# Sliding-window attention: all four head groups moved to the DMA-transpose path, with their steps re-interleaved among the projections

A Trainium2 kernel in Tile, reviewed for correctness before it was run.

## The reference

~~~python
import jax, jax.numpy as jnp
from jax import lax
import numpy as np
D_MODEL = 2048
BATCH = 1
SEQ = 256
DEPTH = 2
RMS_EPS = 1e-5
HEAD_DIM = 64
SWA_Q_HEADS = (D_MODEL // 2) // HEAD_DIM
SWA_GQA_RATIO = 4
SWA_KV_HEADS = SWA_Q_HEADS // SWA_GQA_RATIO
SWA_GROUP = SWA_Q_HEADS // SWA_KV_HEADS
WINDOW = 128
BLOCK = 128
MLSTM_HEADS = 4
MLSTM_V_DIM = (D_MODEL // 2) // MLSTM_HEADS
MLSTM_QK_DIM = MLSTM_V_DIM // 2
MLSTM_CHUNK = 128
GATE_SOFTCAP = 15.0
FOX_HEAD_DIM = 128
FOX_HEADS = D_MODEL // FOX_HEAD_DIM
FOX_BLOCK = 128
FFN_HIDDEN = -(-(8 * D_MODEL) // (3 * 256)) * 256
EVEN_SIZES = (SWA_Q_HEADS * HEAD_DIM, SWA_KV_HEADS * HEAD_DIM, SWA_KV_HEADS * HEAD_DIM,
              MLSTM_HEADS * MLSTM_QK_DIM, MLSTM_HEADS * MLSTM_QK_DIM,
              MLSTM_HEADS * MLSTM_V_DIM, MLSTM_HEADS * MLSTM_V_DIM,
              MLSTM_HEADS, MLSTM_HEADS)
EVEN_IN = sum(EVEN_SIZES)
EVEN_MIX = SWA_Q_HEADS * HEAD_DIM + MLSTM_HEADS * MLSTM_V_DIM
FOX_SIZES = (FOX_HEADS * FOX_HEAD_DIM, FOX_HEADS * FOX_HEAD_DIM, FOX_HEADS * FOX_HEAD_DIM, FOX_HEADS)
FOX_IN = sum(FOX_SIZES)
FOX_MIX = FOX_HEADS * FOX_HEAD_DIM
kernel_name = "hybrid_swa_mlstm_fox_trunk"
def rms_norm(x, g):
    xf = x.astype(jnp.float32)
    y = xf * lax.rsqrt(jnp.mean(xf * xf, axis=-1, keepdims=True) + RMS_EPS)
    return (y * g.astype(jnp.float32)).astype(x.dtype)
def split_cols(t, sizes):
    out, start = [], 0
    for s in sizes:
        out.append(t[..., start:start + s])
        start += s
    return out
def softcap(t):
    return GATE_SOFTCAP * jnp.tanh(t / GATE_SOFTCAP)
def alibi_slopes(n):
    return 2.0 ** (-8.0 * jnp.arange(1, n + 1, dtype=jnp.float32) / n)
def sliding_window_attention(q, k, v, sinks):
    B, S = q.shape[0], q.shape[1]
    nb = S // BLOCK
    qb = q.reshape(B, nb, BLOCK, SWA_KV_HEADS, SWA_GROUP, HEAD_DIM)
    def band(t):
        tb = t.reshape(B, nb, BLOCK, SWA_KV_HEADS, HEAD_DIM)
        prev = jnp.concatenate([jnp.zeros_like(tb[:, :1]), tb[:, :-1]], axis=1)
        return jnp.concatenate([prev, tb], axis=2)
    kb, vb = band(k), band(v)
    qi = jnp.arange(BLOCK)[:, None] + BLOCK
    kj = jnp.arange(2 * BLOCK)[None, :]
    dist = qi - kj
    key_abs = (jnp.arange(nb)[:, None, None] - 1) * BLOCK + kj
    valid = (dist >= 0) & (dist < WINDOW) & (key_abs >= 0)
    slopes = alibi_slopes(SWA_Q_HEADS).reshape(SWA_KV_HEADS, SWA_GROUP, 1, 1)
    scores = jnp.einsum('bnqhgd,bnkhd->bnhgqk', qb, kb,
                        preferred_element_type=jnp.float32) * (HEAD_DIM ** -0.5)
    scores = scores - slopes * dist.astype(jnp.float32)
    scores = jnp.where(valid[:, None, None], scores, -jnp.inf)
    sink = sinks.astype(jnp.float32).reshape(SWA_KV_HEADS, SWA_GROUP, 1, 1)
    m = jnp.maximum(jnp.max(scores, axis=-1, keepdims=True), sink)
    p = jnp.exp(scores - m)
    probs = p / (jnp.sum(p, axis=-1, keepdims=True) + jnp.exp(sink - m))
    out = jnp.einsum('bnhgqk,bnkhd->bnqhgd', probs.astype(v.dtype), vb)
    return out.reshape(B, S, SWA_Q_HEADS * HEAD_DIM)
def mlstm_chunkwise(q, k, v, i_pre, f_pre):
    B, S = q.shape[0], q.shape[1]
    L = MLSTM_CHUNK
    nc = S // L
    H = MLSTM_HEADS
    f32 = jnp.float32
    def chunks(t):
        return jnp.transpose(t.reshape(B, nc, L, H, -1), (0, 3, 1, 2, 4)).astype(f32)
    def gchunks(t):
        return jnp.transpose(t.reshape(B, nc, L, H), (0, 3, 1, 2))
    qc = chunks(q) * (MLSTM_QK_DIM ** -0.5)
    kc, vc = chunks(k), chunks(v)
    log_i = gchunks(i_pre)
    log_f = jax.nn.log_sigmoid(gchunks(f_pre))
    b = jnp.cumsum(log_f, axis=-1)
    b_last = b[..., -1]
    a = b_last[..., None] - b + log_i
    a_max = jnp.max(a, axis=-1)
    w = jnp.exp(a - a_max[..., None])
    dC = jnp.einsum('bhcl,bhcld,bhcle->bhcde', w, kc, vc)
    dn = jnp.einsum('bhcl,bhcld->bhcd', w, kc)
    def step(carry, xs):
        C, n, m = carry
        dC_c, dn_c, bl, am = xs
        m_new = jnp.maximum(bl + m, am)
        decay = jnp.exp(bl + m - m_new)
        scale = jnp.exp(am - m_new)
        C_new = decay[..., None, None] * C + scale[..., None, None] * dC_c
        n_new = decay[..., None] * n + scale[..., None] * dn_c
        return (C_new, n_new, m_new), (C, n, m)
    init = (jnp.zeros((B, H, MLSTM_QK_DIM, MLSTM_V_DIM), f32),
            jnp.zeros((B, H, MLSTM_QK_DIM), f32),
            jnp.zeros((B, H), f32))
    xs = (jnp.moveaxis(dC, 2, 0), jnp.moveaxis(dn, 2, 0),
          jnp.moveaxis(b_last, 2, 0), jnp.moveaxis(a_max, 2, 0))
    _, (C_prev, n_prev, m_prev) = lax.scan(step, init, xs)
    C_prev = jnp.moveaxis(C_prev, 0, 2)
    n_prev = jnp.moveaxis(n_prev, 0, 2)
    m_prev = jnp.moveaxis(m_prev, 0, 2)
    causal = jnp.tril(jnp.ones((L, L), dtype=bool))
    log_D = b[..., :, None] - b[..., None, :] + log_i[..., None, :]
    log_D = jnp.where(causal, log_D, -jnp.inf)
    g = b + m_prev[..., None]
    m_t = jnp.maximum(g, jnp.max(log_D, axis=-1))
    D = jnp.exp(log_D - m_t[..., None])
    inter = jnp.exp(g - m_t)
    qk = jnp.einsum('bhctd,bhcsd->bhcts', qc, kc) * D
    num = jnp.einsum('bhcts,bhcse->bhcte', qk, vc) + \
        inter[..., None] * jnp.einsum('bhctd,bhcde->bhcte', qc, C_prev)
    den = jnp.sum(qk, axis=-1) + inter * jnp.einsum('bhctd,bhcd->bhct', qc, n_prev)
    h = num / jnp.maximum(jnp.abs(den), jnp.exp(-m_t))[..., None]
    return jnp.transpose(h, (0, 2, 3, 1, 4)).reshape(B, S, H, MLSTM_V_DIM)
def swa_mlstm_mixer(xn, w_in, w_out, sinks, b_i, b_f, head_gain):
    B, S = xn.shape[0], xn.shape[1]
    proj = xn @ w_in
    q_s, k_s, v_s, q_m, k_m, v_m, o_m, i_m, f_m = split_cols(proj, EVEN_SIZES)
    attn = sliding_window_attention(q_s.reshape(B, S, SWA_Q_HEADS, HEAD_DIM),
                                    k_s.reshape(B, S, SWA_KV_HEADS, HEAD_DIM),
                                    v_s.reshape(B, S, SWA_KV_HEADS, HEAD_DIM), sinks)
    i_pre = softcap(i_m.astype(jnp.float32) + b_i.astype(jnp.float32))
    f_pre = softcap(f_m.astype(jnp.float32) + b_f.astype(jnp.float32))
    h = mlstm_chunkwise(q_m.reshape(B, S, MLSTM_HEADS, MLSTM_QK_DIM),
                        k_m.reshape(B, S, MLSTM_HEADS, MLSTM_QK_DIM),
                        v_m.reshape(B, S, MLSTM_HEADS, MLSTM_V_DIM), i_pre, f_pre)
    h = rms_norm(h, head_gain.reshape(MLSTM_HEADS, MLSTM_V_DIM))
    o = jax.nn.sigmoid(o_m.astype(jnp.float32)).reshape(B, S, MLSTM_HEADS, MLSTM_V_DIM)
    mem = (o * h).astype(xn.dtype).reshape(B, S, MLSTM_HEADS * MLSTM_V_DIM)
    return jnp.concatenate([attn.astype(xn.dtype), mem], axis=-1) @ w_out
def forgetting_attention_mixer(xn, w_in, b_f, w_out):
    B, S = xn.shape[0], xn.shape[1]
    nb = S // FOX_BLOCK
    proj = xn @ w_in
    q, k, v, f = split_cols(proj, FOX_SIZES)
    to_heads = lambda t: jnp.transpose(t.reshape(B, S, FOX_HEADS, FOX_HEAD_DIM), (0, 2, 1, 3))
    q, k, v = to_heads(q), to_heads(k), to_heads(v)
    log_f = jax.nn.log_sigmoid(f.astype(jnp.float32) + b_f.astype(jnp.float32))
    c = jnp.transpose(jnp.cumsum(log_f, axis=1), (0, 2, 1))
    q_blocks = jnp.moveaxis(q.reshape(B, FOX_HEADS, nb, FOX_BLOCK, FOX_HEAD_DIM), 2, 0)
    c_blocks = jnp.moveaxis(c.reshape(B, FOX_HEADS, nb, FOX_BLOCK), 2, 0)
    pos_blocks = jnp.arange(S).reshape(nb, FOX_BLOCK)
    k_pos = jnp.arange(S)
    scale = FOX_HEAD_DIM ** -0.5
    def one_block(args):
        qb, cb, pb = args
        s = jnp.einsum('bhqd,bhkd->bhqk', qb, k, preferred_element_type=jnp.float32) * scale
        s = s + cb[..., None] - c[:, :, None, :]
        s = jnp.where(pb[:, None] >= k_pos[None, :], s, -jnp.inf)
        p = jax.nn.softmax(s, axis=-1)
        return jnp.einsum('bhqk,bhkd->bhqd', p.astype(v.dtype), v)
    out = lax.map(one_block, (q_blocks, c_blocks, pos_blocks))
    out = jnp.transpose(out, (1, 0, 3, 2, 4)).reshape(B, S, FOX_MIX)
    return out @ w_out
def swiglu(xn, w_gate, w_up, w_down):
    return (jax.nn.silu(xn @ w_gate) * (xn @ w_up)) @ w_down
def setup_inputs(seed: int = 0) -> dict:
    key = jax.random.key(seed)
    ks = jax.random.split(key, 18)
    f32 = jnp.float32
    n_even = (DEPTH + 1) // 2
    n_odd = DEPTH // 2
    nrm = lambda k, shape, s: s * jax.random.normal(k, shape, f32)
    return {
        'x': nrm(ks[0], (BATCH, SEQ, D_MODEL), 1.0),
        'norm_mix': 1.0 + nrm(ks[1], (DEPTH, D_MODEL), 0.02),
        'norm_ffn': 1.0 + nrm(ks[2], (DEPTH, D_MODEL), 0.02),
        'norm_final': 1.0 + nrm(ks[3], (D_MODEL,), 0.02),
        'w_in_even': nrm(ks[4], (n_even, D_MODEL, EVEN_IN), D_MODEL ** -0.5),
        'w_out_even': nrm(ks[5], (n_even, EVEN_MIX, D_MODEL), EVEN_MIX ** -0.5),
        'swa_sinks': nrm(ks[6], (n_even, SWA_Q_HEADS), 0.5),
        'mlstm_b_i': nrm(ks[7], (n_even, MLSTM_HEADS), 0.1),
        'mlstm_b_f': jax.random.uniform(ks[8], (n_even, MLSTM_HEADS), f32, 3.0, 6.0),
        'mlstm_head_gain': 1.0 + nrm(ks[9], (n_even, MLSTM_HEADS * MLSTM_V_DIM), 0.02),
        'w_in_odd': nrm(ks[10], (n_odd, D_MODEL, FOX_IN), D_MODEL ** -0.5),
        'fox_b_f': jax.random.uniform(ks[11], (n_odd, FOX_HEADS), f32, 1.0, 4.0),
        'w_out_odd': nrm(ks[12], (n_odd, FOX_MIX, D_MODEL), FOX_MIX ** -0.5),
        'w_gate': nrm(ks[13], (DEPTH, D_MODEL, FFN_HIDDEN), D_MODEL ** -0.5),
        'w_up': nrm(ks[14], (DEPTH, D_MODEL, FFN_HIDDEN), D_MODEL ** -0.5),
        'w_down': nrm(ks[15], (DEPTH, FFN_HIDDEN, D_MODEL), FFN_HIDDEN ** -0.5),
    }
def reference(x, norm_mix, norm_ffn, norm_final, w_in_even, w_out_even, swa_sinks,
              mlstm_b_i, mlstm_b_f, mlstm_head_gain, w_in_odd, fox_b_f, w_out_odd,
              w_gate, w_up, w_down):
    h = x
    for layer in range(DEPTH):
        j = layer // 2
        xn = rms_norm(h, norm_mix[layer])
        if layer % 2 == 0:
            mix = swa_mlstm_mixer(xn, w_in_even[j], w_out_even[j], swa_sinks[j],
                                  mlstm_b_i[j], mlstm_b_f[j], mlstm_head_gain[j])
        else:
            mix = forgetting_attention_mixer(xn, w_in_odd[j], fox_b_f[j], w_out_odd[j])
        h = h + mix.astype(h.dtype)
        h = h + swiglu(rms_norm(h, norm_ffn[layer]), w_gate[layer], w_up[layer], w_down[layer])
    return rms_norm(h, norm_final)
_drawn_inputs = setup_inputs
def setup_inputs(seed=0):
    import zlib
    import numpy as np
    out = dict(_drawn_inputs(seed))
    spreads = {}
    factors = {'norm_ffn': 2.854,
     'norm_final': 8.649,
     'swa_sinks': 2.866,
     'mlstm_b_i': 64.0,
     'mlstm_head_gain': 6.388}
    for name, (base, spread) in spreads.items():
        noise = np.random.default_rng([zlib.crc32(name.encode()), seed]).standard_normal(out[name].shape)
        drawn = base * np.exp(spread * noise) if base else spread * noise
        out[name] = __import__('jax').numpy.asarray(drawn.astype(out[name].dtype))
    for name, factor in factors.items():
        out[name] = (out[name] * factor).astype(out[name].dtype)
    return out
~~~

## The kernel before

This version passed the check below.

Parts that the change does not touch are left out, as marked.

~~~python
from contextlib import ExitStack
import concourse.bass as bass
import concourse.tile as tile
from concourse import mybir
from concourse._compat import with_exitstack
F32 = mybir.dt.float32
BF16 = mybir.dt.bfloat16
F32R = mybir.dt.float32r
U16 = mybir.dt.uint16
AF = mybir.ActivationFunctionType
ALU = mybir.AluOpType
AX = mybir.AxisListType.X
PSUM = bass.MemoryType.PSUM
DRAM = bass.MemoryType.DRAM
P = 128
D = 2048
S = 256
NT = S // P
KT = D // P
FF = 5632
NB = 512
CK = 2
EPS = 1e-5
NEG = -1.0e30
SWA_H, HD, KVH = 16, 64, 4
ML_H, QK, VD = 4, 128, 256
FOX_H, FD = 16, 128
OFF_QS, OFF_KS = 0, 1024
OFF_QM, OFF_KM, OFF_VM, OFF_OM = 1536, 2048, 2560, 3584
CAP = 15.0
FILL = 16
WARM = 12
ORDER = ((0, 0), (0, 1), (1, 2), (0, 3), (1, 4), (0, 5), (1, 6), (0, 7))
DOWN = {
# ... lines 35 to 37 left out
DOWN_END = ((0, 0), (0, 1), (1, 2), (0, 3), (0, 5), (1, 4), (0, 6), (0, 7))
QK_ORDER = ((0, 0), (0, 1), (1, 2), (0, 4), (1, 3), (0, 5), (1, 6), (0, 7))
V_AT = 8
TURN_QK = (0, 1, 2, 3)
SCORES_AT = -1
HEAD_STEPS = ((0, 1), (0, 2), (0, 1, 3), (2, 1), (0, 3), (1, 2), (2, 3))
TURN_AT = (1, 2, 3, 5)
TURN_DOWN = (2, 3, 4, 6)
MID = 6
MID_DOWN = (4, 5, 5)
RAWS = 4
PARTS = (0, 3, 7, 11)
PASS = ((0, 1, 2, 3), (4, 5, 6), (7, 8, 9, 10))
DOWN_TURNED = ((0, 0), (0, 1), (1, 2), (0, 3), (1, 6), (0, 7), (1, 4), (0, 5))
# ... lines 52 to 74 left out
):
    nc = tc.nc
    sp_ = ctx.enter_context(tc.tile_pool(name="split", bufs=1))
    xh = sp_.tile([P, KT, S], F32R, name="xh")
    xl = sp_.tile([P, KT, S], F32R, name="xl")
    mh = sp_.tile([P, KT, S], F32R, name="mh")
    ml = sp_.tile([P, KT, S], F32R, name="ml")
    wp = ctx.enter_context(tc.tile_pool(name="wp", bufs=6))
    wr = ctx.enter_context(tc.tile_pool(name="wr", bufs=4))
    cp = ctx.enter_context(tc.tile_pool(name="cp", bufs=1))
    sm = ctx.enter_context(tc.tile_pool(name="sm", bufs=2))
    fill = ctx.enter_context(tc.tile_pool(name="fill", bufs=1)).tile([P, FILL], F32, name="fill")
    nc.gpsimd.memset(fill[:, 0:8], 0.0)
    pa = ctx.enter_context(tc.tile_pool(name="pa", bufs=4, space=PSUM))
    pm = ctx.enter_context(tc.tile_pool(name="pm", bufs=4, space=PSUM))
    dp = ctx.enter_context(tc.tile_pool(name="dp", bufs=1, space=DRAM))
    warm = cp.tile([P, 1], F32, name="warm")
# ... lines 92 to 94 left out
    gp = early.enter_context(tc.tile_pool(name="gp", bufs=1))
    xc = gp.tile([P, KT, S], F32, name="xc")
    gT = cp.tile([P, 4 * KT], F32, name="gT")
# ... lines 98 to 101 left out
    def load_raw(w, k0, c0, n, pool=wr, bufs=4):
        raw = pool.tile([P, CK, NB], F32, tag="raw", name="raw", bufs=bufs)
# ... lines 104 to 108 left out
    h = cp.tile([P, NT, D], F32, name="h")
# ... lines 110 to 112 left out
    def load_first(k0):
        raw = wr.tile([P, CK, NB], F32, tag="raw", name="raw", bufs=4)
# ... lines 115 to 125 left out
    ones = cp.tile([P, P], F32, name="ones")
    nc.gpsimd.memset(ones, 1.0)
    pw = pm.tile([P, 4, P], F32, tag="pm", name="pw")
    for i in range(WARM):
        nc.tensor.matmul(pw[:, i % 4, :], ones, ones, start=True, stop=True)
    ident = cp.tile([P, P], F32, name="ident")
# ... lines 132 to 135 left out
    upper = cp.tile([P, P], F32, name="upper")
# ... lines 137 to 139 left out
    mhalf = cp.tile([P, 8], F32, name="mhalf")
    nc.gpsimd.memset(mhalf, -0.5)
    bias_g = cp.tile([P, 8], F32, name="bias_g")
    sink = cp.tile([P, SWA_H], F32, name="sink")
    bias_f = cp.tile([P, FOX_H], F32, name="bias_f")
# ... lines 145 to 160 left out
    def split_chunk(raw, n, parts=1):
        hi = wp.tile([P, CK, NB], F32R, tag="hi", name="hi")
        lo = wp.tile([P, CK, NB], F32R, tag="lo", name="lo")
# ... lines 164 to 176 left out
    def new_acc():
        return [pa.tile([P, NB], F32, tag="acc", name="acc") for _ in range(NT)]
    def run_due(todo, step):
        while todo and todo[0][0] <= step:
            with tc.issue_after(latest[0].ins):
                todo.pop(0)[1]()
    def gemm(acc, lhs, w, c0, n, k_from, k_to, k_all, skew=1, halves=None):
        k0 = k_from
        while k0 < k_to:
# ... lines 186 to 190 left out
            order = [(i, t, acc[t], 0, n, 0) for i, t in order]
            if last and halves:
                head = [it for it in order if it[1] < NT - 1]
                end = [it[0] for it in order if it[1] == NT - 1]
# ... lines 195 to 197 left out
            for i, t, bank_, c0_, c1_, begins in order:
# ... lines 199 to 202 left out
                o = bank_[:, 0 : c1_ - c0_]
                ends = k == k_all - 1 or bool(halves and t == NT - 1 and not last and k == k_all - skew * CK - 1)
                nc.tensor.matmul(o, ah[:, ts], hi, start=(k == begins), stop=False)
                nc.tensor.matmul(o, ah[:, ts], lo, start=False, stop=False)
                last_mm[0] = nc.tensor.matmul(o, al[:, ts], hi, start=False, stop=ends)
            k0 += len(chunks) * CK
    def x_of(k):
        return xh[:, k, :], xl[:, k, :]
    def m_of(k):
        return mh[:, k, :], ml[:, k, :]
    def project(w, c0, n):
        acc = new_acc()
        gemm(acc, x_of, w, c0, n, 0, KT, KT)
        return acc
    sums = {}
    def square_sum(key, n):
        if n == 0:
            sums[key] = sm.tile([P, NT, 4], F32, tag="ss", name="ss")
        for t in range(NT):
            junk = sm.tile([P, NB], BF16, tag="junk", name="junk", bufs=1)
# ... lines 223 to 225 left out
    def rstd(key):
        tot = sm.tile([P, NT], F32, tag="tot", name="tot")
        nc.vector.reduce_sum(tot, sums[key], axis=AX)
        nc.vector.tensor_scalar(tot, tot, 1.0 / D, EPS, op0=ALU.mult, op1=ALU.add)
        r = sm.tile([P, NT], F32, tag="r", name="r")
        last_pow[0] = nc.gpsimd.tensor_tensor(out=r, in0=tot, in1=mhalf[:, 0:NT], op=ALU.pow)
        return r
    def sums_of(room, sh, sl, copies, full=None):
        if full is None:
            full = room.tmp([P, 2, NT, P], "full")
            copies(full.rearrange("p i t q -> p i (t q)"))
# ... lines 237 to 248 left out
    def join_planes(cb, turned):
        for b in range(2):
            one = turned[b] if len(turned) == 2 else turned[0][:, 8 * b : 8 * b + 8, :]
            nc.scalar.copy(
                cb[:, :, b].rearrange("p (k t q) -> p k t q", k=4, t=NT), one.rearrange("p (t k) q -> p k t q", t=NT)
            )
    def turn_scaled(room, idx, n, extra=None):
        hu = h[:, :, n * NB : (n + 1) * NB].bitcast(U16).rearrange("p t (n b) -> p t n b", b=2)
        flat, turned, ct = room.turn_tiles(n % 2)
        for b in range(2):
            nc.scalar.copy(flat[:, b, :].rearrange("p (t n) -> p t n", t=NT), hu[:, :, :, b])
        def start():
            with tc.issue_after(load[0].ins):
                turn_planes(turned, flat)
        def join():
# ... lines 264 to 273 left out
            for half in range(2):
                pair = 2 * n + half
                if extra is None or pair not in mixed_of(ORDER):
                    continue
                m = mixed_of(ORDER).index(pair)
# ... lines 279 to 284 left out
    def split_plain(dst_h, dst_l, src):
        last_split[0] = nc.scalar.copy(dst_h, src)
        nc.vector.tensor_tensor(out=dst_l, in0=src, in1=dst_h.bitcast(F32), op=ALU.subtract)
    def add_out(acc, n):
# ... lines 289 to 291 left out
    def transpose_many(dst, srcs, ps=(pm, "pm")):
        m = len(srcs)
        pt = ps[0].tile([P, 4, P], F32, tag=ps[1], name="ptm")
# ... lines 295 to 297 left out
    def attention(sp, q_of, k_of, v_of, dv, scale, bias0, bias1, k_tile, sinks=None, negc=None, s=None, ps=((pm, "pm"), (pm, "pm")), flats=None):
        if s is None:
            whole = sp.tile([P, 4, 3 * P], F32, tag="s", name="s", bufs=2)
            s = [whole[:, a:4:2, :] for a in range(2)]
        for half in range(2):
            hs = slice(half, 4, 2)
            p0 = ps[half][0].tile([P, 2, P], F32, tag=ps[half][1], name="p0")
# ... lines 305 to 310 left out
            p1 = ps[half][0].tile([P, 2, S], F32, tag=ps[half][1], name="p1")
# ... lines 312 to 318 left out
        mx = sm.tile([P, NT, 4], F32, tag="mx", name="mx")
# ... lines 320 to 322 left out
        neg = sm.tile([P, NT, 4], F32, tag="neg", name="neg")
        den = sm.tile([P, NT, 4], F32, tag="den", name="den")
        if sinks is not None:
            sk = sinks[:, None, :].broadcast_to([P, NT, 4])
            nc.vector.tensor_tensor(out=mx, in0=mx, in1=sk, op=ALU.max)
            nc.vector.tensor_scalar(neg, mx, -1.0, None, op0=ALU.mult)
# ... lines 329 to 339 left out
        if sinks is not None:
            es = sm.tile([P, NT, 4], F32, tag="es", name="es")
            nc.vector.tensor_tensor(out=es, in0=neg, in1=sk, op=ALU.add)
            nc.scalar.activation(es, es, AF.Exp)
            nc.vector.tensor_tensor(out=den, in0=den, in1=es, op=ALU.add)
        rec = sm.tile([P, NT, 4], F32, tag="rec", name="rec")
        nc.vector.reciprocal(rec, den)
        for b in range(NT):
            for j in range(4):
                e = s[j % 2][:, j // 2, parts[b]]
                last_mul[0] = nc.vector.tensor_scalar(e, e, rec[:, b, j : j + 1], None, op0=ALU.mult)
        if sinks is None:
            t01 = sp.tile([P, 6, S], F32, tag="t01", name="t01", bufs=1)
        if flats:
            n = 6 * P
            fu = [f[:, 0:n].bitcast(U16) for f in flats]
            at = t01.rearrange("p g s -> p (g s)") if sinks is None else whole.rearrange("p j n -> p (j n)")
            tu = at.bitcast(U16).rearrange("p (h i q) -> p h i q", h=2, q=P)
            for half in range(2):
                su = s[half].bitcast(U16).rearrange("p j (n b) -> p j n b", b=2)
                for b in range(2):
                    to = fu[half][:, b * n : (b + 1) * n].rearrange("p (j n) -> p j n", j=2)
                    if sinks is None:
                        nc.scalar.copy(to, su[:, :, :, b])
                    else:
                        nc.scalar.copy(to, su[:, :, :, b])
            yield
            with tc.issue_after(load[0].ins):
                for half in range(2):
                    nc.sync.dma_start_transpose(tu[:, half, :, :], fu[half])
            yield
            for half in range(2):
                cb = fu[half].rearrange("p (n b) -> p n b", b=2)
                for b in range(2):
                    nc.scalar.copy(cb[:, :, b].rearrange("p (i q) -> p i q", q=P), tu[:, half, 6 * b : 6 * b + 6, :])
            joined = [f[:, 0:n].rearrange("p (j n) -> p j n", j=2) for f in flats]
            yield
            per = P // dv
            pool, tag = (pa, "acc") if sinks is None else (pm, "pm")
            for q in range(0, 4 // per, 2):
                po = pool.tile([P, 2, S], F32, tag=tag, name="po")
                for i in range(2):
                    for u in range(per):
                        j = (q + i) * per + u
                        o, e = po[u * dv : (u + 1) * dv, i, :], joined[j % 2][:, j // 2, :]
                        nc.tensor.matmul(o, v_of(j, 0), e[:, 0:S], start=True, stop=False)
                        nc.tensor.matmul(o[:, P:S], v_of(j, 1), e[:, S : 3 * P], start=False, stop=True)
                ks = slice(k_tile + q, k_tile + q + 2)
                split_plain(mh[:, ks, :], ml[:, ks, :], po)
            return
        yield
        if sinks is None:
            t0, t1 = t01[:, 0:4, :], t01[:, 4:6, :].rearrange("p a (j q) -> p (a j) q", q=P)
        else:
            t0 = sp.tile([P, 4, S], F32, tag="t0", name="t0", bufs=1)
            t1 = sp.tile([P, 4, P], F32, tag="t1", name="t1", bufs=1)
        for half in range(2):
            pt = pm.tile([P, 2, S], F32, tag="pm", name="pp")
            for jj in range(2):
                j = 2 * half + jj
                for b in range(NT):
                    nc.tensor.transpose(pt[:, jj, b * P : (b + 1) * P], s[j % 2][:, j // 2, b * P : (b + 1) * P], ident)
            nc.scalar.copy(t0[:, 2 * half : 2 * half + 2, :], pt)
        pt = pm.tile([P, 4, P], F32, tag="pm", name="pp1")
        for j in range(4):
            nc.tensor.transpose(pt[:, j, :], s[j % 2][:, j // 2, 2 * P : 3 * P], ident)
        nc.vector.tensor_copy(t1, pt)
        def pv(po, j):
            nc.tensor.matmul(po, v_of(j, 0), t0[:, j, :], start=True, stop=False)
            nc.tensor.matmul(po[:, P : 2 * P], v_of(j, 1), t1[:, j, :], start=False, stop=True)
        yield
        per = P // dv
        for q in range(0, 4 // per, 2):
            po = pm.tile([P, 2, S], F32, tag="pm", name="po")
            for i in range(2):
                for u in range(per):
                    pv(po[u * dv : (u + 1) * dv, i, :], (q + i) * per + u)
            ks = slice(k_tile + q, k_tile + q + 2)
            split_plain(mh[:, ks, :], ml[:, ks, :], po)
    def run_next(pending):
# ... lines 420 to 422 left out
    def out_proj(w, idx, key, extra, room, begun=None, lead=0):
        last = KT - 4
        pending = []
        if lead:
            second = [new_acc() for _ in range(2)]
            gemm(second[0], m_of, w, 2 * NB, NB, 0, lead, KT)
        for n0 in (0, 2):
            if n0 == 0 and begun:
                accs = begun
            else:
                accs = second if lead else [new_acc() for _ in range(2)]
            for i in range(2):
                if n0:
                    for k0 in range(0, last, 4):
                        if i or k0 >= lead:
                            gemm(accs[i], m_of, w, (n0 + i) * NB, NB, k0, k0 + 4, KT)
                        if (k0 or lead) if i else k0 >= lead:
                            run_next(pending)
                gemm(accs[i], m_of, w, (n0 + i) * NB, NB, last, KT, KT)
                add_out(accs[i], n0 + i)
                pending += turn_scaled(room, idx, n0 + i, extra)
# ... lines 444 to 451 left out
    def bank(par, name):
        return pm.tile([P, NB], F32, tag="pm", name=name) if par else pa.tile([P, NB], F32, tag="acc", name=name)
    class Room:
        def __init__(self, pool, raws=RAWS, two=None):
            self.pool, self.raws, self.two_ = pool, raws, two
        def raw(self, m, w, k0, c0):
            if self.two_ and m == 0:
                return load_raw(w, k0, c0, NB)
            return load_raw(w, k0, c0, NB, self.pool, self.raws)
        def t4(self):
            return self.pool.tile([P, 2, NB], F32, tag="t4", name="t4", bufs=1)
        def two(self):
            if self.two_:
                self.two_.append(self.two_.pop(0))
                if self.two_[-1] is None:
                    return [wp.tile([P, CK, NB], F32R, tag=tag, name=tag) for tag in ("hi", "lo")]
                return self.two_[-1]
            return [self.pool.tile([P, 2, NB], F32R, tag=tag, name=tag, bufs=2) for tag in ("ht", "lt")]
        def c(self):
            return self.pool.tile([P, 4, NB], F32, tag="c", name="c", bufs=1)
        def tmp(self, shape, name):
            return self.pool.tile(shape, F32, tag="tmp", name=name, bufs=2)
        def turn_tiles(self, odd):
            if odd:
                a, b, ct = (self.pool.tile([P, 2 * NB], F32, tag="raw", name="turn", bufs=self.raws) for _ in range(3))
# ... lines 477 to 481 left out
            turned = [self.pool.tile([P, 8, P], U16, tag="tmp", name="turned", bufs=2) for _ in range(2)]
            return flat, turned, c[:, 0:2, :].rearrange("p a n -> p (a n)")
    class Inside(Room):
        def __init__(self, pool, raws, two, at):
            super().__init__(pool, raws, two)
            self.at, self.turn = at, 0
        def t4(self):
            return self.at[:, 1, 0 : 2 * NB].rearrange("p (a n) -> p a n", a=2)
        def c(self):
            return self.at[:, 0, :].rearrange("p (a n) -> p a n", a=4)
        def tmp(self, shape, name):
            self.turn = 1 - self.turn
            v = self.at[:, 1, (2 + self.turn) * NB : (3 + self.turn) * NB]
            if len(shape) == 2:
                return v
# ... lines 497 to 507 left out
    def pair_group(room, par, lhs, sums, mats, order, todo=(), row=lambda k: k, late=None):
# ... lines 509 to 511 left out
        kinds = [kind for kind, _ in order]
        t0, t1 = slice(0, P), slice(P, 2 * P)
        for pos, (kind, pair) in enumerate(order):
            k0 = 2 * pair
            if not kind:
                last = pos == len(order) - 1
                walk = [(i, t) for i in range(CK) for t in range(NT)]
                if last:
                    walk.sort(key=lambda it: it[1])
                for m, (w, c0) in enumerate(mats):
                    hi, lo = load_chunk(w, row(k0), c0, NB)
                    run_due(todo, pos)
                    for i, t in walk:
                        ah, al = lhs(k0 + i)
                        ts = slice(t * P, (t + 1) * P)
                        three(
                            plain[m][t], ah[:, ts], al[:, ts], hi[:, i, :], lo[:, i, :],
                            pos == 0 and i == 0, last and i == CK - 1,
                        )
                continue
            first, last = 1 not in kinds[:pos], 1 not in kinds[pos + 1 :]
            if first:
                prods = [bank(1 - par, "prod") for _ in range(4)]
            ra, rb = (room.raw(m, w, row(k0), c0) for m, (w, c0) in enumerate(mats))
            with ExitStack() as held:
                if first and late:
                    held.enter_context(tc.issue_after(late.ins))
                hg, lg = split_chunk(ra, NB)
# ... lines 540 to 543 left out
                hu = wp.tile([P, CK, NB], F32R, tag="hi", name="hi")
                lu = wp.tile([P, CK, NB], F32R, tag="lo", name="lo")
# ... lines 546 to 548 left out
            ht, lt = [], []
            for two in (t4, rb):
                hs, ls = room.two()
                split_plain(hs, ls, two)
                ht += [hs[:, 0, :], hs[:, 1, :]]
                lt += [ls[:, 0, :], ls[:, 1, :]]
            sh, sl = sums(pair)
            xa, la = lhs(k0)
            xb, lb = lhs(k0 + 1)
            three(prods[0], xa[:, t0], la[:, t0], hg[:, 0, :], lg[:, 0, :], first, last)
            three(plain[0][0], xb[:, t0], lb[:, t0], hg[:, 1, :], lg[:, 1, :], False, False)
            three(plain[1][0], sh[:, 3, :], sl[:, 3, :], hu[:, 1, :], lu[:, 1, :], False, False)
            three(prods[1], sh[:, 0, :], sl[:, 0, :], ht[0], lt[0], first, last)
# ... lines 562 to 572 left out
    def ffn(layer, fp, room, pending, sx, sd, key, idx_next=None, key_next=None, finish=None, then=None):
# ... lines 574 to 579 left out
        for part, (g0, g1) in enumerate(zip(PARTS, PARTS[1:])):
# ... lines 581 to 583 left out
            for g in PASS[part]:
# ... lines 585 to 600 left out
                turned = [fp.tile([P, 8, P], U16, tag="tmp", name="turned") for _ in range(2)]
# ... lines 602 to 626 left out
            def close(acc, n):
                if not end:
                    add_out(acc, n)
                elif idx_next is None:
                    finish(acc, n, gf)
                else:
# ... lines 633 to 638 left out
            for n0 in (0, 2):
                if end and idx_next is None and n0 == 2:
                    for n in (2, 3):
                        acc = new_acc()
                        halves = [pm.tile([P, NB // 2], F32, tag="pm", name="half") for _ in range(2)] if n == 3 else None
                        gemm(acc, m_of, wd, n * NB, NB, 0, nk, nk, skew=3 if n == 3 else 1, halves=halves)
                        if halves:
                            finish(acc, n, gf, halves)
# ... lines 647 to 649 left out
                plain, c = pair_group(
# ... lines 651 to 654 left out
                    [(wd, n0 * NB), (wd, (n0 + 1) * NB)],
                    DOWN_END if end and n0 == 2 else order,
                    todo + list(zip(TURN_DOWN, pending[0::2] + pending[1::2])),
                    row=lambda k, nk=nk, by=4 * (part == 1): (k + by) % nk,
# ... lines 659 to 662 left out
                if end and idx_next is None:
                    gf = [fp.tile([P, CK, NB], F32, tag="raw", name="gf", bufs=RAWS) for _ in range(2)]
# ... lines 665 to 677 left out
    def close_layer(layer, w_out, idx, key, begun=None, **rest):
        with tc.tile_pool(name=f"fp{layer}", bufs=2) as fp:
            nd = max(len(mixed_of(o)) for o in DOWN.values())
            sd = [fp.tile([P, nd, 4, P], F32R, name=f"sd{i}", bufs=1) for i in range(2)]
# ... lines 682 to 686 left out
    def fold(plain, c, scales):
        for m in range(2):
            for t in range(NT):
                o, f = c[:, 2 * m + t, :], scales[m][:, t : t + 1]
                nc.scalar.mul(o, o, f)
                nc.vector.scalar_tensor_tensor(out=o, in0=plain[m][t], scalar=f, in1=o, op0=ALU.mult, op1=ALU.add)
    acc0 = new_acc()
    for k0, k1 in ((0, 2), (2, 4), (4, 6), (6, 8), (8, 12), (12, 16)):
        with ExitStack() as order:
# ... lines 696 to 699 left out
        for k in range(k0, k1):
# ... lines 701 to 703 left out
            )
        gemm(acc0, x_of, wi, OFF_KS, NB, k0, k1, KT)
        if k0 == 8:
            with tc.issue_after(load[0].ins):
                nc.sync.dma_start(xc[:, 12:16, :], xt[:, 12:16, :])
    early.close()
    acc1 = new_acc()
    for n in range(4):
        gemm(acc1, x_of, wi, OFF_QS, NB, 4 * n, 4 * n + 4, KT)
        if n == 3:
            with tc.issue_after(load[0].ins):
# ... lines 715 to 719 left out
    with tc.tile_pool(name="ev", bufs=1) as ev:
        dist = ev.tile([P, S], F32, name="dist")
# ... lines 722 to 728 left out
        gain = ev.tile([P, ML_H * VD], F32, name="gain")
        with tc.issue_after(last_pow[0].ins):
            nc.gpsimd.dma_start(gain, mlstm_head_gain[0].partition_broadcast(P))
        def natural(sp, acc, n, name, scale=r):
            t_ = sp.tile([P, NT, n], F32, tag=name, name=name)
# ... lines 734 to 736 left out
        og = ev.tile([P, NT, ML_H * VD], F32, name="og")
# ... lines 738 to 742 left out
        with tc.tile_pool(name="sw", bufs=1) as sw:
            nk = KVH * HD
            kd = sw.tile([P, NT, KVH, 2, HD], F32, name="kd")
            vs = sw.tile([P, NT, nk], F32, name="vs")
# ... lines 747 to 753 left out
            ks = sw.tile([P, KVH, S], F32, name="ks")
            def turned(dst, src):
                whole = dst.rearrange("p g s -> p (g s)").bitcast(U16)
                flat = whole.rearrange("p (b n) -> p b n", b=2)
                su = src.bitcast(U16)
                for b in range(2):
                    nc.scalar.copy(flat[:, b, :], su.rearrange("p (n b) -> p n b", b=2)[:, :, b])
                room_ = su.rearrange("p (b i q) -> p b i q", b=2, q=P)
                with tc.issue_after(load[0].ins):
                    turn_planes([room_[:, b, :, :] for b in range(2)], flat)
                cb = whole.rearrange("p (n b) -> p n b", b=2)
                for b in range(2):
                    nc.scalar.copy(
                        cb[:, :, b].rearrange("p (g t q) -> p g t q", g=4, t=NT),
                        room_[:, b, :, :].rearrange("p (t g) q -> p g t q", t=NT),
                    )
                return dst
            turned(ks, kd.rearrange("p t g a d -> p (t g a d)"))
            def queries(qn):
                return turned(sw.tile([P, 4, S], F32, tag="qt", name="qt", bufs=1), qn.rearrange("p t n -> p (t n)"))
            def flats_of(g):
                if g not in (1,):
                    return None
                at = (h[:, 0, 0 : 2 * NB], h[:, 0, 2 * NB : 4 * NB]) if g % 2 else (h[:, 1, 0 : 2 * NB], h[:, 1, 2 * NB : 4 * NB])
                return at
            def swa(g, qall):
                qt = qall[:, (g % 2) * 2 : (g % 2) * 2 + 2, :]
                bias = sw.tile([P, 4, S], F32, tag="alibi", name="bias", bufs=2)
                for j in range(4):
                    slope = 2.0 ** (-8.0 * (4 * g + j + 1) / SWA_H)
                    nc.gpsimd.tensor_scalar(bias[:, j, :], dist, -slope, 1.0, op0=ALU.mult, op1=ALU.mult)
                def half_of(j):
                    return slice((j % 2) * HD, (j % 2 + 1) * HD)
                yield from attention(
# ... lines 788 to 795 left out
                    2 * g,
                    sinks=sink[:, 4 * g : 4 * g + 4],
                    flats=flats_of(g),
                )
            qn = natural(sw, acc1, NB, "qn")
            qall = queries(qn)
            zero, one = swa(0, qall), swa(1, qall)
            next(zero)
            next(one)
            qacc = new_acc()
            gemm(qacc, x_of, wi, OFF_QS + NB, NB, 0, 8, KT)
            gemm(qacc, x_of, wi, OFF_QS + NB, NB, 8, 12, KT)
            next(one)
            gemm(qacc, x_of, wi, OFF_QS + NB, NB, 12, KT, KT)
            next(zero)
            next(zero, None)
            qn = natural(sw, qacc, NB, "qn")
            qall = queries(qn)
            tacc, oacc = new_acc(), new_acc()
            c_t, c_o = OFF_OM + 768, OFF_OM + NB
            gemm(tacc, x_of, wi, c_t, 264, 0, 4, KT)
            next(one)
            next(one, None)
            two, three_ = swa(2, qall), swa(3, qall)
            next(two)
            next(three_)
            gemm(tacc, x_of, wi, c_t, 264, 4, KT, KT)
            gemm(oacc, x_of, wi, c_o, 256, 0, 4, KT)
            next(two)
            gemm(oacc, x_of, wi, c_o, 256, 4, 8, KT)
            next(two, None)
            gemm(oacc, x_of, wi, c_o, 256, 8, KT, KT)
            acc = tacc
            gates = ev.tile([P, NT, 8], F32, name="gates")
            for t in range(NT):
                nc.vector.scalar_tensor_tensor(
                    out=gates[:, t, :], in0=acc[t][:, 256:264], scalar=r[:, t : t + 1], in1=bias_g, op0=ALU.mult, op1=ALU.add
                )
            gate_out(acc, 768, 256)
            nc.scalar.activation(gates, gates, AF.Tanh, scale=1.0 / CAP)
            nc.vector.tensor_scalar(gates, gates, CAP, None, op0=ALU.mult)
            ig = gates[:, :, 0:4]
            nlf = ev.tile([P, NT, 4], F32, name="nlf")
            with tc.issue_after(last_exp[0].ins):
                nc.scalar.activation(nlf, gates[:, :, 4:8], AF.Exp, scale=-1.0)
            ln_ = nc.scalar.activation(nlf, nlf, AF.Ln, bias=1.0)
            with tc.issue_after(ln_.ins):
                gate_out(oacc, NB, 256)
            oacc = new_acc()
            gemm(oacc, x_of, wi, OFF_OM, NB, 0, 4, KT)
            next(three_)
            gemm(oacc, x_of, wi, OFF_OM, NB, 4, 6, KT)
            next(three_, None)
            pu = pm.tile([P, NB], F32, tag="pm", name="pu")
            for c in range(NT):
                uo = pu[0:4, c * P : (c + 1) * P]
                nc.tensor.matmul(uo, ig[:, c, :], ident, start=True, stop=False)
                nc.tensor.matmul(uo, nlf[:, c, :], upper, start=False, stop=True)
            nc.tensor.matmul(pu[0:4, 2 * P : 2 * P + 1], nlf[:, 0, :], ones[:, 0:1], start=True, stop=True)
            ut = ev.tile([4, 2 * P + 1], F32, name="ut")
            nc.vector.tensor_copy(ut, pu[0:4, 0 : 2 * P + 1])
            mt = ev.tile([4, S], F32, name="mt")
            edge = ev.tile([4, 42], F32, name="edge")[:, 0:2]
# ... lines 859 to 865 left out
            )
            gemm(oacc, x_of, wi, OFF_OM, NB, 6, 10, KT)
        pn = pm.tile([P, NB], F32, tag="pm", name="pn")
        for c in range(NT):
# ... lines 870 to 874 left out
        nat = ev.tile([P, 3, NT, 4], F32, name="nat")
        nc.vector.tensor_copy(nat.rearrange("p a c h -> p (a c h)"), pn[:, 0:24])
        un = ev.tile([P, NT, 4], F32, name="un")
        nc.vector.tensor_tensor(out=un, in0=ig, in1=nat[:, 0, :, :], op=ALU.add)
        ex = ev.tile([P, 4, 4], F32, name="ex")
# ... lines 880 to 882 left out
        nc.scalar.activation(ex, ex, AF.Exp)
        gemm(oacc, x_of, wi, OFF_OM, NB, 10, 14, KT)
        scratch_m = dp.tile([ML_H, S], F32, name="scratch_m")
        nc.gpsimd.dma_start(scratch_m, mt)
        with tc.tile_pool(name="mp", bufs=1) as mp:
            s0 = [mp.tile([P, len(mixed_of(QK_ORDER)), 4, P], F32R, name=f"s0{i}") for i in range(2)]
            dt_ = mp.tile([P, ML_H, NT, P], F32, name="dt_")
            qmt, kmt = (mp.tile([P, ML_H, S], F32, name=nm) for nm in ("qmt", "kmt"))
            ce = mp.tile([P, ML_H, VD + 1], F32, name="ce")
            ve = mp.tile([P, NT, ML_H, VD + 1], F32, name="ve")
# ... lines 893 to 904 left out
            for j, pair in enumerate(mixed_of(QK_ORDER)):
                sums_from(room, s0[0][:, j, :, :], s0[1][:, j, :, :], x_of, pair)
            def sums_m(pair):
                j = mixed_of(QK_ORDER).index(pair)
                return s0[0][:, j, :, :], s0[1][:, j, :, :]
            gemm(oacc, x_of, wi, OFF_OM, NB, 14, KT, KT)
            gate_out(oacc, 0, NB)
            rq = sm.tile([P, NT], F32, tag="rq", name="rq")
            nc.vector.tensor_scalar(rq, r, QK**-0.5, None, op0=ALU.mult)
            plain, c = pair_group(room, 1, x_of, sums_m, [(wi, OFF_QM), (wi, OFF_KM)], QK_ORDER)
            fold(plain, c, (rq, r))
            qm, km = c[:, 0:2, :], c[:, 2:4, :]
# ... lines 917 to 920 left out
            ):
                whole = dst.rearrange("p g s -> p (g s)").bitcast(U16)
                flat = whole.rearrange("p (b n) -> p b n", b=2)
                turned = room_[:, 0 : 2 * NB].bitcast(U16).rearrange("p (b i q) -> p b i q", b=2, q=P)
                for b in range(2):
                    nc.scalar.copy(flat[:, b, :].rearrange("p (t n) -> p t n", t=NT), cu[:, 2 * m : 2 * m + 2, :, b])
                def start(flat=flat, turned=turned):
                    with tc.issue_after(load[0].ins):
                        turn_planes([turned[:, b, :, :] for b in range(2)], flat)
                def join(whole=whole, turned=turned):
                    cb = whole.rearrange("p (n b) -> p n b", b=2)
                    for b in range(2):
                        nc.scalar.copy(
                            cb[:, :, b].rearrange("p (g t q) -> p g t q", g=4, t=NT),
                            turned[:, b, :, :].rearrange("p (t g) q -> p g t q", t=NT),
# ... lines 936 to 938 left out
            qsc = mp.tile([P, ML_H, QK], F32, name="qsc")
            kw = mp.tile([P, ML_H, QK], F32, name="kw")
# ... lines 941 to 944 left out
            qst = mp.tile([P, ML_H, P], F32, name="qst")
            def mlstm(hh):
# ... lines 947 to 950 left out
                hv = mp.tile([P, NT, VD], F32, tag="hv", name="hv", bufs=2)
                st = sm.tile([P, 4, NT], F32, tag="st", name="st")
                for c in range(NT):
# ... lines 954 to 964 left out
                    junk = sm.tile([P, NB], BF16, tag="junk", name="junk", bufs=1)
# ... lines 966 to 987 left out
                for b in range(2):
                    nc.scalar.copy(fu[:, b, :], hu[:, :, b])
                yield
                with tc.issue_after(load[0].ins):
# ... lines 992 to 994 left out
                for b in range(2):
                    nc.scalar.copy(
                        cb[:, :, b].rearrange("p (i t q) -> p i t q", i=2, t=NT),
                        tu[:, b, :, :].rearrange("p (t i) q -> p i t q", t=NT),
                    )
                split_plain(mh[:, k : k + 2, :], ml[:, k : k + 2, :], flat.rearrange("p (i s) -> p i s", i=2))
            plain, c = pair_group(
                room, 0, x_of, sums_m, [(wi, OFF_VM), (wi, OFF_VM + NB)], QK_ORDER, list(zip(TURN_QK, starts + joins))
            )
            nc.gpsimd.memset(ve[:, :, :, VD : VD + 1], 1.0)
# ... lines 1005 to 1027 left out
            for c in range(NT):
                pq = pa.tile([P, ML_H, P], F32, tag="acc", name="pq")
# ... lines 1030 to 1041 left out
    late = ctx.enter_context(tc.tile_pool(name="late", bufs=1))
    sx = [late.tile([P, len(mixed_of(ORDER)), 4, P], F32R, name=f"sx{i}") for i in range(2)]
    wi1 = w_in_odd[0]
    VT = 2 * FD
# ... lines 1046 to 1048 left out
    FIRST_ODD = [(0, 0, NB, k) for k in range(0, 8, 2)] + [(1, 14 * FD, VT + FOX_H, k) for k in range(0, 8, 2)]
# ... lines 1050 to 1061 left out
    with tc.tile_pool(name="od", bufs=1) as od:
        def nat1(acc, n, name, bufs=1):
            t_ = od.tile([P, NT, n], F32, tag=name, name=name, bufs=bufs)
# ... lines 1065 to 1071 left out
        fg = od.tile([P, NT, FOX_H], F32, name="fg")
# ... lines 1073 to 1082 left out
        nl = od.tile([P, NT, FOX_H], F32, name="nl")
# ... lines 1084 to 1096 left out
        pc = pm.tile([P, NB], F32, tag="pm", name="pcf")
# ... lines 1098 to 1100 left out
        negc = od.tile([P, NT, FOX_H], F32, name="negc")
        nc.vector.tensor_copy(negc.rearrange("p t h -> p (t h)"), pc[:, 0 : 2 * FOX_H])
        pr = pm.tile([P, NB], F32, tag="pm", name="prf")
# ... lines 1104 to 1106 left out
        negct = od.tile([FOX_H, S], F32, name="negct")
        nc.vector.tensor_copy(negct, pr[0:FOX_H, 0:S])
        scratch = dp.tile([FOX_H, S], F32, name="scratch")
        nc.gpsimd.dma_start(scratch, negct)
        last_join = [None]
        def turn_heads(c, places):
            cu = c.bitcast(U16).rearrange("p a (n b) -> p a n b", b=2)
            heads, starts, joins = [], [], []
            for m, turned in enumerate(places):
                a = od.tile([P, 4, S], F32, tag=("qt", "kt")[m], name="heads", bufs=2)
# ... lines 1117 to 1137 left out
        def small_places():
            return [od.tile([P, 8, P], U16, tag="tmp", name="turned", bufs=2) for _ in range(2)]
        def attend(i, heads, s, ps, flats=None):
            qt, kt = heads
            cb1 = od.tile([P, 4, S], F32, tag="cb1", name="cb1", bufs=1)
            nc.gpsimd.dma_start(cb1, scratch[4 * i : 4 * i + 4, :].partition_broadcast(P))
            cb0 = od.tile([P, 4, P], F32, tag="cb0", name="cb0", bufs=1)
# ... lines 1145 to 1172 left out
        for i in range(4):
# ... lines 1174 to 1178 left out
            if i == 0:
                t0 = od.tile([P, 6, S], F32, tag="t01", name="turn0", bufs=1)[:, 0:4, :]
# ... lines 1181 to 1185 left out
            spare = [
                od.tile([P, CK, NB], F32, tag="raw", name="s", bufs=2)
# ... lines 1188 to 1238 left out
    fs = cp.tile([P, NT, 5], F32, name="fs")
    ft = cp.tile([P, 3, NT], F32, name="ft")
    def finish(acc, n, gf, halves=None):
        gn_ = gf[n // CK][:, n % CK, :]
        for t in range(NT):
# ... lines 1244 to 1248 left out
            for a in range(pieces):
# ... lines 1250 to 1252 left out
                junk = sm.tile([P, NB], BF16, tag="junk", name="junk", bufs=1)
# ... lines 1254 to 1276 left out
_INS = [
# ... lines 1278 to 1294 left out
_OUTS = [((1, S, D), "float32")]
def kernel(**inputs):
# ... lines 1297 to 1307 left out
    for name in _INS:
        a = _np.ascontiguousarray(inputs[name])
        arrays[f"in_{name}_dram"] = a
        args.append(
            nc.dram_tensor(f"in_{name}_dram", a.shape, _mybir.dt.from_np(a.dtype), kind="ExternalInput").ap()
        )
    for i, (shape, dtype) in enumerate(_OUTS):
        dt = _mybir.dt.from_np(_np.dtype(dtype))
        args.append(nc.dram_tensor(f"out_{i}_dram", shape, dt, kind="ExternalOutput").ap())
# ... lines 1317 to 1321 left out
~~~

## The change

The change routes the probability transposes of all four sliding-window head groups through `dma_start_transpose` instead of TensorE, using the idle `h` tile for the 16-bit planes. Groups 0 and 1 transpose into a shared `t01` tile, so their score slots free early for groups 2 and 3. Groups 2 and 3 transpose back into their own score tile. The generator steps are spread among the `qacc`, `tacc` and `oacc` projections so that DMA and ScalarE work hides behind matmuls.

~~~diff
--- before.py
+++ after.py
@@ -347,23 +347,23 @@
         for b in range(NT):
             for j in range(4):
                 e = s[j % 2][:, j // 2, parts[b]]
                 last_mul[0] = nc.vector.tensor_scalar(e, e, rec[:, b, j : j + 1], None, op0=ALU.mult)
+        wide = sinks is None or k_tile < 4
         if sinks is None:
             t01 = sp.tile([P, 6, S], F32, tag="t01", name="t01", bufs=1)
         if flats:
             n = 6 * P
             fu = [f[:, 0:n].bitcast(U16) for f in flats]
-            at = t01.rearrange("p g s -> p (g s)") if sinks is None else whole.rearrange("p j n -> p (j n)")
+            if wide and sinks is not None:
+                t01 = sp.tile([P, 6, S], F32, tag="t01", name="t01", bufs=1)
+            at = (t01.rearrange("p g s -> p (g s)") if wide else whole.rearrange("p j n -> p (j n)"))
             tu = at.bitcast(U16).rearrange("p (h i q) -> p h i q", h=2, q=P)
             for half in range(2):
                 su = s[half].bitcast(U16).rearrange("p j (n b) -> p j n b", b=2)
                 for b in range(2):
                     to = fu[half][:, b * n : (b + 1) * n].rearrange("p (j n) -> p j n", j=2)
-                    if sinks is None:
-                        nc.scalar.copy(to, su[:, :, :, b])
-                    else:
-                        nc.scalar.copy(to, su[:, :, :, b])
+                    nc.scalar.copy(to, su[:, :, :, b])
             yield
             with tc.issue_after(load[0].ins):
                 for half in range(2):
                     nc.sync.dma_start_transpose(tu[:, half, :, :], fu[half])
@@ -390,10 +390,10 @@
         yield
         if sinks is None:
             t0, t1 = t01[:, 0:4, :], t01[:, 4:6, :].rearrange("p a (j q) -> p (a j) q", q=P)
         else:
-            t0 = sp.tile([P, 4, S], F32, tag="t0", name="t0", bufs=1)
-            t1 = sp.tile([P, 4, P], F32, tag="t1", name="t1", bufs=1)
+            t01 = sp.tile([P, 6, S], F32, tag="t01", name="t01", bufs=1)
+            t0, t1 = t01[:, 0:4, :], t01[:, 4:6, :].rearrange("p a (j q) -> p (a j) q", q=P)
         for half in range(2):
             pt = pm.tile([P, 2, S], F32, tag="pm", name="pp")
             for jj in range(2):
                 j = 2 * half + jj
@@ -771,9 +771,9 @@
             turned(ks, kd.rearrange("p t g a d -> p (t g a d)"))
             def queries(qn):
                 return turned(sw.tile([P, 4, S], F32, tag="qt", name="qt", bufs=1), qn.rearrange("p t n -> p (t n)"))
             def flats_of(g):
-                if g not in (1,):
+                if g not in (0, 1, 2, 3):
                     return None
                 at = (h[:, 0, 0 : 2 * NB], h[:, 0, 2 * NB : 4 * NB]) if g % 2 else (h[:, 1, 0 : 2 * NB], h[:, 1, 2 * NB : 4 * NB])
                 return at
             def swa(g, qall):
@@ -801,31 +801,31 @@
             qall = queries(qn)
             zero, one = swa(0, qall), swa(1, qall)
             next(zero)
             next(one)
-            qacc = new_acc()
-            gemm(qacc, x_of, wi, OFF_QS + NB, NB, 0, 8, KT)
-            gemm(qacc, x_of, wi, OFF_QS + NB, NB, 8, 12, KT)
-            next(one)
-            gemm(qacc, x_of, wi, OFF_QS + NB, NB, 12, KT, KT)
-            next(zero)
-            next(zero, None)
+            qacc = project(wi, OFF_QS + NB, NB)
             qn = natural(sw, qacc, NB, "qn")
             qall = queries(qn)
             tacc, oacc = new_acc(), new_acc()
             c_t, c_o = OFF_OM + 768, OFF_OM + NB
+            two, three_ = swa(2, qall), swa(3, qall)
             gemm(tacc, x_of, wi, c_t, 264, 0, 4, KT)
+            next(zero)
+            gemm(tacc, x_of, wi, c_t, 264, 4, 8, KT)
+            next(zero)
             next(one)
-            next(one, None)
-            two, three_ = swa(2, qall), swa(3, qall)
             next(two)
             next(three_)
-            gemm(tacc, x_of, wi, c_t, 264, 4, KT, KT)
+            gemm(tacc, x_of, wi, c_t, 264, 8, KT, KT)
+            next(zero, None)
+            next(one)
             gemm(oacc, x_of, wi, c_o, 256, 0, 4, KT)
+            next(one, None)
             next(two)
             gemm(oacc, x_of, wi, c_o, 256, 4, 8, KT)
+            next(two)
+            gemm(oacc, x_of, wi, c_o, 256, 8, KT, KT)
             next(two, None)
-            gemm(oacc, x_of, wi, c_o, 256, 8, KT, KT)
             acc = tacc
             gates = ev.tile([P, NT, 8], F32, name="gates")
             for t in range(NT):
                 nc.vector.scalar_tensor_tensor(
@@ -841,8 +841,9 @@
             ln_ = nc.scalar.activation(nlf, nlf, AF.Ln, bias=1.0)
             with tc.issue_after(ln_.ins):
                 gate_out(oacc, NB, 256)
             oacc = new_acc()
+            next(three_)
             gemm(oacc, x_of, wi, OFF_OM, NB, 0, 4, KT)
             next(three_)
             gemm(oacc, x_of, wi, OFF_OM, NB, 4, 6, KT)
             next(three_, None)
~~~

## The check

The check is the build for the chip, then a run in the instruction-level simulator with its race detector on. The run must end, and the outputs must be finite and agree with the reference within bounds. The ways it can end:

A. it passes
B. a data race: two accesses to the same memory (SBUF, PSUM or DRAM) that nothing orders, a PSUM bank conflict among them
C. a semaphore race: a wait that different increments can meet, or an increment or clear that is not ordered with a wait and can change what the wait sees
D. deadlock or hang: instructions wait on each other for ever, whether the build finds the cycle, the simulator stops, or the run times out
E. NaN or inf turns up in an output or on the way
F. wrong values: finite, but they differ from the reference by more than the check allows
G. a read of memory that was never written or still holds another tile's data, or an access out of bounds
H. the build refuses the kernel: no space, an operand or instruction that the hardware rules do not allow, or a check of the builder such as low-precision accumulation
I. the chip stops the program with an error

## The review, before the run

**Step counts.** The `flats` path yields three times: after the plane copies, after the transposes, and after the join. Each generator therefore needs four `next` calls. The new schedule gives `zero`, `one`, `two` and `three_` four each, the last with a `None` default. Safe.

**Score slots (`tag="s"`, bufs=2).** `two` and `three_` need the slots of `zero` and `one`. With `wide` true for `k_tile` 0 and 2, the last access to those score tiles is the plane copy in step 1. The slots are therefore free when `next(two)` and `next(three_)` are traced. Safe.

**`t01` (bufs=1).** The `t01` of `zero` is written in its step 2 and last read in its step 3. The `t01` of `one` is first written in its own step 2, which is traced afterwards. Safe, and no slot cycle.

**Space.** The old `t0` (4 KiB per partition) and `t1` (2 KiB) become one 6 KiB `t01`. Unchanged.

**Shapes.** `t01` and `whole` both hold 1536 fp32, or 3072 u16, which is 2 × 12 × 128. `flats` slices are 1024 wide and 768 are used. Safe.

**`qt` and `alibi`.** `qt` (bufs=1) and `alibi` (bufs=2) are consumed within step 1, before the second `queries` call or the next groups. Safe.

**PSUM.** PV on this path uses `pm`, while the projections hold `pa`. No bank is shared.

**The `h` planes deserve the least trust.** `flats_of` has two buffer pairs, chosen by `g % 2`. Groups 0 and 2 both get `h[:, 1, ...]`, and groups 1 and 3 both get `h[:, 0, ...]`. Each pair is live from the plane copy in step 1 until PV in step 4, because `joined` is a view of the same `flats`. Trace order for `h[:, 1]`:

1. `zero` step 1 writes its planes, and step 2 transposes them into `t01`.
2. `zero` step 3 writes the joined fp32 probabilities back into `h[:, 1]`.
3. `next(two)` step 1 runs `nc.scalar.copy(to, su[:, :, :, b])` into the same bytes.
4. `gemm(tacc, ..., 8, KT, KT)`, then `next(zero, None)` runs PV reading `joined[j % 2]`, which now holds the planes of group 2.

For `h[:, 0]`:

1. `next(one)` step 2 transposes out.
2. `next(three_)` step 1 overwrites with the planes of group 3.
3. `next(one)` step 3 writes the join of group 1 over them, and group 1 itself comes out right.
4. `next(three_)` step 2 transposes the joined data of group 1 as if it were the planes of group 3.

Dependency tracking follows trace order on `h`, so every one of these accesses is ordered. The race detector has nothing to report, and the bytes are initialised and belong to a live tile. The data is simply another group's.

**What the wrong bytes look like.** In each half, the first 384 fp32 of `joined` (j = 0) overlay plane b = 0, the low 16-bit words of the probabilities. Two neighbouring low words make one fp32, so its exponent comes from mantissa noise. About half of the 2 × 384 entries per partition survive the mask. That leaves roughly 128 × 192 ≈ 24,000 such fp32 per half.

About 1 in 256 has exponent 0xFF, so close to 100 NaN bit patterns per half are expected, besides values near 1e38. Both PV matmuls read all of `e[:, 0:S]` and `e[:, S : 3 * P]`. One NaN poisons every head-dim output of its query column. `split_plain` copies it to `mh` and `ml`, and the output projection mixes it into whole rows. Group 3 suffers similarly: half of its rejoined high words are low words of group 1.

The old version had one user, `g not in (1,)`, so the pair was never shared.

**Unseen.** The excerpt does not show when `h` receives the residual. The old code already used `h[:, 0]` as scratch, so a later load is likely, but its coverage of `h[:, 1]` cannot be confirmed. The clobber above does not depend on it.

Chances: A 4%, B 2%, C 1%, D 3%, E 79%, F 7%, G 2%, H 2%, I 0%.

Forecast: E

## The result

The version produced NaN or inf.

~~~text
NonfiniteError: h_98 has 55 nan elements, 0.1678466796875%
~~~

## The repair

A later version passed the same check. Against the failing version:

~~~diff
--- before.py
+++ after.py
@@ -352,18 +352,20 @@
         if sinks is None:
             t01 = sp.tile([P, 6, S], F32, tag="t01", name="t01", bufs=1)
         if flats:
             n = 6 * P
             fu = [f[:, 0:n].bitcast(U16) for f in flats]
             if wide and sinks is not None:
                 t01 = sp.tile([P, 6, S], F32, tag="t01", name="t01", bufs=1)
             at = (t01.rearrange("p g s -> p (g s)") if wide else whole.rearrange("p j n -> p (j n)"))
             tu = at.bitcast(U16).rearrange("p (h i q) -> p h i q", h=2, q=P)
+            if sinks is not None:
+                yield
             for half in range(2):
                 su = s[half].bitcast(U16).rearrange("p j (n b) -> p j n b", b=2)
                 for b in range(2):
                     to = fu[half][:, b * n : (b + 1) * n].rearrange("p (j n) -> p j n", j=2)
                     nc.scalar.copy(to, su[:, :, :, b])
             yield
             with tc.issue_after(load[0].ins):
                 for half in range(2):
                     nc.sync.dma_start_transpose(tu[:, half, :, :], fu[half])
@@ -797,39 +799,43 @@
                     sinks=sink[:, 4 * g : 4 * g + 4],
                     flats=flats_of(g),
                 )
             qn = natural(sw, acc1, NB, "qn")
             qall = queries(qn)
             zero, one = swa(0, qall), swa(1, qall)
             next(zero)
             next(one)
             qacc = project(wi, OFF_QS + NB, NB)
+            next(zero)
+            next(one)
             qn = natural(sw, qacc, NB, "qn")
             qall = queries(qn)
             tacc, oacc = new_acc(), new_acc()
             c_t, c_o = OFF_OM + 768, OFF_OM + NB
             two, three_ = swa(2, qall), swa(3, qall)
             gemm(tacc, x_of, wi, c_t, 264, 0, 4, KT)
             next(zero)
             gemm(tacc, x_of, wi, c_t, 264, 4, 8, KT)
-            next(zero)
             next(one)
             next(two)
             next(three_)
+            next(zero)
             gemm(tacc, x_of, wi, c_t, 264, 8, KT, KT)
             next(zero, None)
             next(one)
             gemm(oacc, x_of, wi, c_o, 256, 0, 4, KT)
             next(one, None)
             next(two)
+            next(three_)
             gemm(oacc, x_of, wi, c_o, 256, 4, 8, KT)
             next(two)
             gemm(oacc, x_of, wi, c_o, 256, 8, KT, KT)
+            next(two)
             next(two, None)
             acc = tacc
             gates = ev.tile([P, NT, 8], F32, name="gates")
             for t in range(NT):
                 nc.vector.scalar_tensor_tensor(
                     out=gates[:, t, :], in0=acc[t][:, 256:264], scalar=r[:, t : t + 1], in1=bias_g, op0=ALU.mult, op1=ALU.add
                 )
             gate_out(acc, 768, 256)
             nc.scalar.activation(gates, gates, AF.Tanh, scale=1.0 / CAP)
~~~

## Which parts matter

Each of these was run through the same check:

- only the part of the repair at lines 361 to 361 (from `for half in range(2):`) of the failing version: read memory that it had not written, or went out of bounds ("RuntimeError: Attempt to read data for sbuf tensor mh_60 (id: 8) accessed memory that's uninitialized")
- only the part of the repair at lines 806 to 806 (from `qn = natural(sw, qacc, NB, "qn")`) of the failing version: was refused by the build ("StopIteration:  /   line 1321, in kernel: trunk(tc, *args) /   line 816, in trunk: next(zero)")
- only the part of the repair at lines 818 to 818 (from `gemm(tacc, x_of, wi, c_t, 264, 8, KT, KT)`) of the failing version: was refused by the build ("StopIteration:  /   line 1320, in kernel: trunk(tc, *args) /   line 818, in trunk: next(zero)")
- only the part of the repair at lines 824 to 824 (from `gemm(oacc, x_of, wi, c_o, 256, 4, 8, KT)`) of the failing version: was refused by the build ("StopIteration:  /   line 1320, in kernel: trunk(tc, *args) /   line 848, in trunk: next(three_)")
- only the part of the repair at lines 827 to 827 (from `next(two, None)`) of the failing version: was refused by the build ("StopIteration:  /   line 1320, in kernel: trunk(tc, *args) /   line 827, in trunk: next(two)")
- the repair without its part at lines 361 to 361 (from `for half in range(2):`) of the failing version: was refused by the build ("StopIteration:  /   line 1323, in kernel: trunk(tc, *args) /   line 819, in trunk: next(zero)")

## Why

**The fault.** `flats_of` now serves four groups with two buffer pairs. The choice is `if g % 2`, so groups 0 and 2 share `h[:, 1, ...]` and groups 1 and 3 share `h[:, 0, ...]`. Inside `attention`, a pair is live from the plane copy `nc.scalar.copy(to, su[:, :, :, b])` until the PV matmuls. The reason is `joined = [f[:, 0:n]...]`, which is a view of those same bytes. The new schedule starts group 2 and group 3 inside that span.

Each generator on this path has four steps: planes, transposes, join, PV. On `h[:, 1]` the code order is:

1. `zero` steps 1 to 3 run. They end with the joined fp32 probabilities of group 0 in `h[:, 1]`.
2. `next(two)`, its step 1, writes group 2's u16 planes over them.
3. `next(zero, None)`, its step 4, reads `e[:, 0:S]` from those planes as fp32.

Every access is ordered and every byte has been written, so neither the race detector nor the uninitialised-read check objects.

**The message.** 55 is 0.1678466796875% of 32768, and 32768 is 128 × 256, the shape of `e[:, 0:S]`. For j = 0, the first 256 fp32 overlay 512 entries of plane b = 0, the low 16-bit words. Two low words make one fp32 whose exponent is mantissa noise. The mask zeroes about half the probabilities, which leaves about 128 × 128 noisy values. With 1 in 256 at exponent 0xFF, about 64 NaNs are expected, and 55 fits. The j = 1 slice would fit as well, but j = 0 comes first in the loop.

Group 3 is damaged too. `next(three_)` puts its planes in `h[:, 0]`, the join of `one` then overwrites them, and the second step of `three_` transposes group 1's data. No run shown reached that far.

**The repair.** The new `yield` under `if sinks is not None:` splits step 1, so scores and softmax can run early without touching `h`. Each generator now has five steps. The first `next(two)` and `next(three_)` no longer write `h`. Group 2's plane copy moves to the `next(two)` after `next(zero, None)`. The inserted `next(three_)`, line 824, puts group 3's plane copy after `next(one, None)`. Each pair is therefore free before it is written again, which cures the fault.

The calls at 806 and 827 supply the fifth step for `zero`, `one` and `two`. The other two changes, dropping `next(zero)` after the 4-to-8 `gemm` and inserting it at 818, only move the join of `zero` later. Either place precedes group 2's plane copy, so by reading this move is not part of the cure. Leaving out only that move was not run.

**The part runs.** They show that the yield and the calls belong together. Any tested group of added calls without the yield makes a plain `next` the fourth call of a four-step generator, which runs to its end there, hence `StopIteration`. The yield alone leaves every generator one call short: the last `next(..., None)` stops after the join, PV is never traced, and `mh_60` is read unwritten. That run reports no NaN, but PV is missing from it, so it does not show by itself that the yield cures the overwrite.

A smaller cure may be to keep four steps and move the first `next(two)` after `next(zero, None)` and the first `next(three_)` after `next(one, None)`. Not run.

The message does not name the instruction. The shape, the count and the code order point to the PV matmul of `zero`.

## On a chip

Yes. The overwrite is in the program's own order, so a chip would also compute group 0 from group 2's planes and group 3 from group 1's data, with NaN bit patterns among the operands. This rests on the code; no chip run is shown.

## The review in hindsight

The review named the cause and the letter. The deciding step was taking the live range of the `h` pair "from the plane copy in step 1 until PV in step 4, because `joined` is a view of the same `flats`", and then listing the `next` calls in code order against it. That put `next(two)` between the join and the PV of `zero`.

Its count of four steps per generator is confirmed by the `StopIteration` runs for `zero`, `two` and `three_`; `one` runs the same code.

Its estimate of close to 100 NaN patterns per half covers 384 columns. Scaled to the 256 columns of `e[:, 0:S]` it gives about 64, against 55 reported. It followed the NaN on into `mh` and the output projection, but the tool stopped already at `h`. No real flaw in the argument.

## What to carry to other kernels

When a generator-style stage gains more users, list for each scratch buffer the step that first writes it and the step that last reads it, views included. Then walk the `next` calls in order and see whether another user of the same buffer starts in between. Slices of one long-lived tile get no slot protection: tracking keeps the accesses in code order, so a wrong code order gives ordered, initialised, wrong data that no race check reports. When a yield is added or removed, recount every `next`: one plain call too many stops the build, and one too few before a `next(..., None)` silently drops the last step.
